# A change to a kernel

A Trainium2 kernel in Tile for eight cores. Each change is traced through the code before it is run; then its result is given, and at the end why.

## The inputs

From the reference program:

~~~python
D_MODEL = 4096
BATCH = 1
SEQ = 256
DEPTH = 1
MEM_LEN = 256
HEAD_DIM = 128
DIL_GROUPS = ((128, 1), (512, 4), (2048, 16))
ATTN_WIDTH = 3 * D_MODEL // 8
CONV_WIDTH = 3 * D_MODEL // 8
XATTN_WIDTH = D_MODEL // 4
MIX_WIDTH = ATTN_WIDTH + CONV_WIDTH + XATTN_WIDTH
N_ATTN_HEADS = ATTN_WIDTH // HEAD_DIM
HEADS_PER_DIL = N_ATTN_HEADS // len(DIL_GROUPS)
N_XATTN_HEADS = 4
XATTN_HEAD_DIM = XATTN_WIDTH // N_XATTN_HEADS
CONV_K = 3
IN_COLS = 4 * ATTN_WIDTH + 4 * CONV_WIDTH + 2 * XATTN_WIDTH
BLOCK = 128
ROPE_THETA = 10000.0
EPS = 1e-6
NEG_INF = -1e30
kernel_name = "hybrid_dilated_conv_memory_layer"
_drawn_inputs = setup_float32
def setup_float32(seed: int = 0) -> dict:
    key = jax.random.key(0)
    ks = jax.random.split(key, 10)
    f32 = jnp.float32
    x = jax.random.normal(ks[0], (BATCH, SEQ, D_MODEL), f32)
    mem = jax.random.normal(ks[1], (BATCH, MEM_LEN, D_MODEL), f32)
    pre_norm = 1.0 + 0.05 * jax.random.normal(ks[2], (DEPTH, D_MODEL), f32)
    w_in = jax.random.normal(ks[3], (DEPTH, D_MODEL, IN_COLS), f32) * D_MODEL ** -0.5
    conv_w = jax.random.normal(ks[4], (DEPTH, CONV_K, CONV_WIDTH), f32) * CONV_K ** -0.5
    mem_norm = 1.0 + 0.05 * jax.random.normal(ks[5], (DEPTH, D_MODEL), f32)
    w_mem_kv = jax.random.normal(ks[6], (DEPTH, D_MODEL, 2 * XATTN_WIDTH), f32) * D_MODEL ** -0.5
    w_out = jax.random.normal(ks[7], (DEPTH, MIX_WIDTH, D_MODEL), f32) * MIX_WIDTH ** -0.5
    post_norm = 1.0 + 0.05 * jax.random.normal(ks[8], (DEPTH, D_MODEL), f32)
    return {"x": x, "mem": mem, "pre_norm": pre_norm, "w_in": w_in, "conv_w": conv_w,
            "mem_norm": mem_norm, "w_mem_kv": w_mem_kv, "w_out": w_out,
            "post_norm": post_norm}
def setup_float32(seed=0):
    import zlib
    import numpy as np
    out = dict(_drawn_inputs(seed))
    spreads = {}
    factors = {'mem_norm': 8.0}
    for name, (base, spread) in spreads.items():
        noise = np.random.default_rng([zlib.crc32(name.encode()), seed]).standard_normal(out[name].shape)
        drawn = base * np.exp(spread * noise) if base else spread * noise
        out[name] = __import__('jax').numpy.asarray(drawn.astype(out[name].dtype))
    for name, factor in factors.items():
        out[name] = (out[name] * factor).astype(out[name].dtype)
    return out
def setup_inputs():
    return {k: jnp.asarray(v).astype(jnp.bfloat16) for k, v in setup_float32(0).items()}
~~~

## The kernel

This version passes the check below. Lines that stand in the diff are not repeated here, as marked.

~~~python
# ... lines 1 to 3 stand in the diff
from concourse.libnrt import (
    PhysicalAddress,
    get_dma_mask_from_physical,
    logical_to_physical_core_id,
)
BF = mybir.dt.bfloat16
F32 = mybir.dt.float32
ALU = mybir.AluOpType
ACTF = mybir.ActivationFunctionType
AX = mybir.AxisListType
POOL = mybir.EngineType.Pool
EPS = 1e-6
D = 4096
# ... lines 17 to 25 stand in the diff
        inv = 1.0 / (10000.0 ** (np.arange(half, dtype=np.float64) / half))
        ang = inv[:, None] * np.asarray(pos, np.float64)[None, :]
        return np.cos(ang), np.sin(ang)
    pos = np.arange(S)
    c, s = cs(64, pos)
    ca = np.concatenate([c, c], 0)
    sa = np.concatenate([-s, s], 0)
# ... lines 33 to 43 stand in the diff
    for h in range(2):
        i = np.arange(128)[:, None] + 128 * h
        for g, dil in enumerate((1, 4, 16)):
            d = i - j
            ok = (d >= 0) & (d % dil == 0) & (d // dil <= 128)
            out[h, :, g, :] = np.where(ok, 0.0, -1e30)
    return out.reshape(2, 128, 3 * S)
def _arm_targets(arm):
    node = arm.node_id_4
# ... lines 53 to 65 stand in the diff
    mem = ins["mem"][0]
    w_in = ins["w_in"][0]
    w_mkv = ins["w_mem_kv"][0]
    w_out = ins["w_out"][0]
    conv_w = ins["conv_w"][0]
    pre = ins["pre_norm"]
    memn = ins["mem_norm"]
    post = ins["post_norm"]
# ... lines 74 to 96 stand in the diff
        psum = es.enter_context(tc.psum_pool(name="ps", bufs=6))
# ... lines 98 to 259 stand in the diff
                    nc.tensor.matmul(
                        acc1[u // 2][:, u % 2, :],
                        lhsT=w1[c][:, k, u * 128 : (u + 1) * 128],
                        rhs=xT[:, kk, :],
                        start=(kk == 0 and u % 2 == 0),
# ... lines 265 to 281 stand in the diff
            r = one.tile([128, 2], F32, name=nm + "r")
            nc.vector.reciprocal(r[:], v[:])
            bps = psum_t.tile([128, S], F32, name="tp")
            for t in range(2):
                rb = one.tile([128, 128], F32, name="rb")
                nc.vector.tensor_copy(rb[:], r[:, t : t + 1].to_broadcast([128, 128]))
                nc.tensor.matmul(
                    bps[:, t * 128 : (t + 1) * 128], lhsT=rb[:], rhs=identf[:],
                    start=True, stop=True,
                )
# ... lines 292 to 309 stand in the diff
            nc.vector.tensor_tensor(
                out=t2[0:64, :], in0=acc(u)[64:128, :], in1=tab[0:64, 1, :], op=ALU.mult
            )
# ... lines 313 to 323 stand in the diff
                t2 = work.tile([128, S], F32, name="t2")
                nc.vector.tensor_tensor(out=t1[:], in0=p, in1=cos, op=ALU.mult)
                nc.vector.tensor_tensor(out=t2[:], in0=q, in1=sin, op=ALU.mult)
                nc.gpsimd.tensor_tensor(out=outs_[o], in0=th(t1[:]), in1=th(t2[:]), op=op)
# ... lines 328 to 435 stand in the diff
        sc = one.tile([128, 3, S], F32, name="sc")
        sps0 = psum.tile([128, 2, S], F32, name="acc")
        sps1 = psum.tile([128, 2, S], F32, name="acc")
        sps = [sps0[:, 0, :], sps0[:, 1, :], sps1[:, 0, :]]
        for g in range(3):
            for t in range(2):
                nc.tensor.matmul(
                    sps[g][:, t * 128 : (t + 1) * 128], lhsT=q3[:, g, :], rhs=k4[:, t, g, :],
                    start=True, stop=True, skip_group_check=True,
                )
        mask3 = mask[:].rearrange("p (g s) -> p g s", g=3)
        for g in range(3):
            nc.vector.scalar_tensor_tensor(
                out=sc[:, g, :], in0=sps[g], scalar=128.0**-0.5, in1=mask3[:, g, :],
                op0=ALU.mult, op1=ALU.add,
            )
        def softmax(sc_ap, n, scale, nm):
            nmx = one.tile([128, 1], F32, name=nm + "nmx")
            nc.vector.tensor_reduce(nmx[:], sc_ap, axis=AX.X, op=ALU.max, negate=True)
            if scale != 1.0:
                nc.vector.tensor_scalar(nmx[:], nmx[:], scale, None, op0=ALU.mult)
            p = one.tile([128, n], BF, name=nm + "p")
            ssum = one.tile([128, 1], F32, name=nm + "sum")
            nc.scalar.activation(
                p[:], sc_ap, ACTF.Exp, bias=nmx[:], scale=scale, accum_out=ssum[:]
            )
            rs = one.tile([128, 1], F32, name=nm + "rs")
            nc.vector.reciprocal(rs[:], ssum[:])
            dg = one.tile([128, 128], BF, name=nm + "dg")
            nc.vector.tensor_scalar(dg[:], ident[:], rs[:], None, op0=ALU.mult)
            return p, dg
        p, dg = softmax(sc[:].rearrange("p g s -> p (g s)"), 3 * S, 1.0, "a")
        vps = psum_t.tile([128, 6, 128], BF, name="tp")
        for t in range(2):
            for g in range(3):
                nc.tensor.transpose(vps[:, t * 3 + g, :], v4[:, t, g, :], ident[:])
        vt = one.tile([128, 6, 128], BF, name="vt")
        nc.vector.tensor_copy(vt[:], vps[:])
        pT = one.tile([128, 6, 128], BF, name="pT")
        for half in range(2):
            pps = psum.tile([128, 3, 128], F32, name="acc")
            for b in range(3):
                blk = half * 3 + b
                nc.tensor.matmul(
                    pps[:, b, :], lhsT=p[:, blk * 128 : (blk + 1) * 128], rhs=dg[:],
                    start=True, stop=True, skip_group_check=True,
                )
            nc.scalar.copy(pT[:, half * 3 : half * 3 + 3, :], pps[:])
        ops = psum.tile([128, 3, 128], F32, name="acc")
        for g in range(3):
            for t in range(2):
                nc.tensor.matmul(
                    ops[:, g, :], lhsT=vt[:, t * 3 + g, :], rhs=pT[:, g * 2 + t, :],
                    start=(t == 0), stop=(t == 1), skip_group_check=True,
                )
        zz = one.tile([128, 5, 128], F32, name="zz")
        zcat = can1[:, 1920:2304].rearrange("p (g s) -> p g s", g=3)
        nc.scalar.activation(zz[:, 0:3, :], zcat, ACTF.Tanh, scale=0.5)
        zxc = cZX.rearrange("p (g s) -> p g s", g=2)
        nc.scalar.activation(zz[:, 3:5, :], zxc, ACTF.Tanh, scale=0.5)
        nc.vector.scalar_tensor_tensor(
            out=zz[:, 0:3, :], in0=zz[:, 0:3, :], scalar=1.0, in1=zcat, op0=ALU.add, op1=ALU.mult
        )
        nc.vector.scalar_tensor_tensor(
# ... lines 500 to 508 stand in the diff
        xps = psum.tile([128, S], F32, name="acc")
        for t in range(2):
            for u in range(2):
                nc.tensor.matmul(
                    xps[:, t * 128 : (t + 1) * 128], lhsT=qx[:, u, :], rhs=mk[:, t, u, :],
                    start=(u == 0), stop=(u == 1), skip_group_check=True,
                )
        px, dgx = softmax(xps[:], S, 256.0**-0.5, "x")
        mvps = psum_t.tile([128, 4, 128], BF, name="tp")
        for t in range(2):
            for u in range(2):
                nc.tensor.transpose(mvps[:, t * 2 + u, :], mv[:, t, u, :], ident[:])
        mvt = one.tile([128, 4, 128], BF, name="mvt")
        nc.vector.tensor_copy(mvt[:], mvps[:])
        pxps = psum.tile([128, 2, 128], F32, name="acc")
        for t in range(2):
            nc.tensor.matmul(
                pxps[:, t, :], lhsT=px[:, t * 128 : (t + 1) * 128], rhs=dgx[:],
                start=True, stop=True, skip_group_check=True,
            )
        pxT = one.tile([128, 2, 128], BF, name="pxT")
        nc.scalar.copy(pxT[:], pxps[:])
        oxps = psum.tile([128, 2, 128], F32, name="acc")
        for u in range(2):
            for t in range(2):
                nc.tensor.matmul(
                    oxps[:, u, :], lhsT=mvt[:, t * 2 + u, :], rhs=pxT[:, t, :],
# ... lines 536 to 631 stand in the diff
                out=msg[:, 513:514], in0=pss[:], in1=msg[:, 512:513], op=ALU.subtract
            )
            fin = finall[:, t]
            inc = cc.remote_dma_broadcast_einops(
                fin, msg[:], remote_sem=cc.sems[t], repeat="R p s -> S p R s"
            )
            cc.wait_inc(cc.sems[t], inc, acquire=[fin])
            parts = fin[:, :, 512:514]
            v = work.tile([128, 1], F32, name="fv")
            nc.vector.tensor_reduce(v[:], parts, axis=AX.XY, op=ALU.add)
            nc.vector.tensor_scalar(v[:], v[:], 1.0 / D, EPS, op0=ALU.mult, op1=ALU.add)
# ... lines 643 to 649 stand in the diff
                    scalar=v[:],
                    in1=xn[:, t, hf * 2048 : (hf + 1) * 2048].rearrange("p (r c) -> p r c", r=4),
                    op0=ALU.mult,
                    op1=ALU.add,
                )
                nc.sync.dma_start(
                    out=out[t * 128 : (t + 1) * 128, hf * 2048 : (hf + 1) * 2048],
                    in_=ot[:].rearrange("p r c -> p (r c)"),
                )
        ces.close()
~~~

## The check

Each version is built for the chip and then run in the instruction-level simulator with its race detector on. The run must end, and the outputs must be finite and agree with the reference within bounds. A version can fail by a data race, a semaphore race, a deadlock, NaN or inf, wrong values, a read of memory that it has not written, or a refusal by the build. The simulator fills memory that was never written with NaN and refuses most reads of bytes that still belong to an earlier tile. Tile gives a tile its slot at its first write; tiles of one tag take their slots in the order in which the code first writes them, while other ready work may be reordered; a deadlock over slots is found when the kernel is built. The race detector takes semaphore waits and drains, with what follows from them, as order. Queue order serves between TensorE's matmuls and transposes, except in the row-tile case below; on another engine it does not order a compute instruction's write after an earlier compute instruction's read, whatever the distance. It also counts as data races, when nothing orders them, two engines on one PSUM bank and 32-partition quadrant, reads included; two matmuls from different row tiles of one tiling mode into one bank and quadrant; and two Pool instructions in which different Q7 cores both read or both write the same 16 partitions, the cores being counted from each operand's start partition. A wait on an engine's compute instruction covers its earlier compute instructions. Most reads of SBUF or PSUM bytes last written under another tensor's name are refused, padding included.

## Change 1, to the kernel above

~~~diff
--- before.py
+++ after.py
@@ -1,3 +1,5 @@
+from contextlib import ExitStack
+import ml_dtypes
 import numpy as np
 import concourse.bass as bass
 from concourse import mybir
@@ -17,9 +19,12 @@
 S = 256
 KT = 32
 def input_shard_spec():
+    chip = ("core_a", "core_b", "hbm")
     return {
-        "w_out": (None, None, ("core_a", "core_b", "hbm")),
-        "post_norm": (None, ("core_a", "core_b", "hbm")),
+        "w_out": (None, None, chip),
+        "post_norm": (None, chip),
+        "mem": (None, None, chip),
+        "mem_norm": (None, chip),
     }
 def _rope_tables():
     def cs(half, pos):
@@ -33,11 +38,13 @@
     cx, sx = cs(128, pos + S)
     cm, sm = cs(128, pos)
     one, zero = np.ones((128, S)), np.zeros((128, S))
-    per_h = [
+    per_m = [
         np.stack([ca, sa, cx, sx, one, zero]),
-        np.stack([ca, sa, one, zero, cm, sm]),
+        np.stack([ca, sa, cx, sx, one, zero]),
+        np.stack([one, zero, one, zero, cm, sm]),
+        np.stack([one, zero, one, zero, cm, sm]),
     ]
-    return np.stack(per_h).astype(np.float32)
+    return np.stack(per_m).astype(np.float32)
 def _masks():
     out = np.zeros((2, 128, 3, S), np.float32)
     j = np.arange(S)[None, :]
@@ -53,13 +60,22 @@
     r = arm.logical % 8
     chip = arm.logical - r
     got = {}
-    for q in (r, r ^ 1):
-        ph = logical_to_physical_core_id(chip + q, node, trn_type="TRN2")
+    for q in range(4):
+        ph = logical_to_physical_core_id(chip + r - r % 4 + q, node, trn_type="TRN2")
         got[q] = (
             PhysicalAddress.from_phys(ph),
             get_dma_mask_from_physical(int(arm) % 128, ph),
         )
     return r, got
+def _split_engines(masks, counts):
+    taken, got = 0, []
+    for mask, n in zip(masks, counts):
+        free = [e for e in range(16) if mask >> e & 1 and not taken >> e & 1][:n]
+        assert len(free) == n, (masks, counts)
+        m = sum(1 << e for e in free)
+        taken |= m
+        got.append(m)
+    return got
 def kernel(tc, ins, outs):
     nc = tc.nc
     x = ins["x"][0]
@@ -74,23 +90,16 @@
     out = outs[0][0]
     groups = [list(range(8))]
     rope_d = nc.inline_tensor(_rope_tables(), name="rope_tabs")
-    import ml_dtypes
     mask_d = nc.inline_tensor(_masks().astype(ml_dtypes.bfloat16), name="mask_tabs")
     ident_np = np.eye(128, dtype=np.float32)
     identf_d = nc.inline_tensor(ident_np, name="ident_f")
     ident_d = nc.inline_tensor(ident_np.astype(ml_dtypes.bfloat16), name="ident_b")
-    sel_np = np.zeros((2, 128, 2), np.float32)
-    sel_np[0, :, 0] = 1.0
-    sel_np[1, :, 0] = 0.5
-    sel_np[1, :, 1] = 0.5
-    sel_d = nc.inline_tensor(sel_np, name="sel_tab")
     def core_idx(eng):
         pid = eng.partition_id()
-        return pid, eng.snap(pid // 2), eng.snap(pid % 2)
-    from contextlib import ExitStack
+        return pid, eng.snap(pid // 4), eng.snap(pid % 4), eng.snap(pid % 2)
     with ExitStack() as es:
         consts = es.enter_context(tc.sbuf_pool(name="consts", bufs=1))
-        wpool = es.enter_context(tc.sbuf_pool(name="wts", bufs=7))
+        wpool = es.enter_context(tc.sbuf_pool(name="wts", bufs=10))
         big = es.enter_context(tc.sbuf_pool(name="big", bufs=1))
         work = es.enter_context(tc.sbuf_pool(name="work", bufs=2))
         one = es.enter_context(tc.sbuf_pool(name="one", bufs=1))
@@ -98,162 +107,133 @@
         psum_t = es.enter_context(tc.psum_pool(name="pst", bufs=2))
         can1 = one.tile([128, 2816], BF, name="can1")
         can2 = one.tile([128, 2, 2, 2, 128], BF, name="can2")
-        can3 = one.tile([128, 258], BF, name="can3")
-        yAt = one.tile([128, 8, 6, 128], BF, name="yAt")
-        yBt = one.tile([128, 8, S], BF, name="yBt")
-        yAall, yBall = yAt[:], yBt[:]
+        ySall = one.tile([128, 8, 3, 128], BF, name="ySall")
+        yXall = one.tile([128, 8, 2, 128], BF, name="yXall")
+        yTall = one.tile([128, 8, S], BF, name="yTall")
+        yHall = one.tile([128, 8, S], BF, name="yHall")
+        mTall = big.tile([128, 8, 1028], BF, name="mTall", tag="mT")
         ces = ExitStack()
         cc = ces.enter_context(
             tc.collective(
                 replica_groups=groups,
-                shared_outs=[can1[:], can2[:], can3[:], yAall, yBall],
-                sems=5,
-            )
-        )
-        pid_s, i_s, h_s = core_idx(nc.sync)
-        pid_a, i_a, h_a = core_idx(nc.scalar)
+                shared_outs=[t[:] for t in (can1, can2, ySall, yXall, yTall, yHall, mTall)],
+                sems=7,
+            )
+        )
+        pid_s, s_s, m_s, h_s = core_idx(nc.sync)
+        pid_a, s_a, m_a, h_a = core_idx(nc.scalar)
         ident = consts.tile([128, 128], BF, name="ident")
-        identf = consts.tile([128, 128], F32, name="identf")
         nc.scalar.dma_start(out=ident[:], in_=ident_d[:, :])
         gam = consts.tile([128, 128], BF, name="gam")
         nc.vector.memset(gam[:], 0.0)
         nc.scalar.dma_start(out=gam[0:32, :], in_=pre[0].rearrange("(j p) -> j p", p=128))
-        nc.scalar.dma_start(out=gam[32:64, :], in_=memn[0].rearrange("(j p) -> j p", p=128))
-        nc.scalar.dma_start(
-            out=gam[64:67, :], in_=conv_w[:, bass.ds(i_a * 384 + h_a * 128, 128)]
-        )
-        nc.scalar.dma_start(
-            out=gam[96:99, :], in_=conv_w[:, bass.ds(i_a * 384 + 256, 128)]
-        )
-        nc.scalar.dma_start(out=identf[:], in_=identf_d[:, :])
-        rope = consts.tile([128, 6, S], F32, name="rope")
-        nc.scalar.dma_start(
-            out=rope[:], in_=rope_d[bass.ds(h_a, 1)].rearrange("o t p s -> p (o t) s")
-        )
-        mask = consts.tile([128, 3 * S], BF, name="mask")
-        nc.scalar.dma_start(
-            out=mask[:], in_=mask_d[bass.ds(h_a, 1)].rearrange("o p s -> p (o s)")
-        )
-        sel = consts.tile([128, 2], F32, name="sel")
-        nc.scalar.dma_start(
-            out=sel[:], in_=sel_d[bass.ds(h_a, 1)].rearrange("o p s -> p (o s)")
-        )
-        gpost = consts.tile([128, 512], BF, name="gpost")
-        nc.scalar.dma_start(out=gpost[:], in_=post[0:1, :].partition_broadcast(128))
+        nc.scalar.dma_start(out=gam[32:36, :], in_=memn[0].rearrange("(j p) -> j p", p=128))
+        nc.scalar.dma_start(out=gam[64:67, :], in_=conv_w[:, bass.ds(pid_a * 192, 128)])
+        nc.scalar.dma_start(out=gam[96:99, 0:64], in_=conv_w[:, bass.ds(pid_a * 192 + 128, 64)])
         xn = big.tile([128, 2, D], BF, name="xn")
-        mn = big.tile([128, 2, D], BF, name="mn", tag="mn")
+        mn = one.tile([128, 2, 512], BF, name="mn", tag="mn")
         x_v = x.rearrange("(t p) d -> p t d", p=128)
         m_v = mem.rearrange("(t p) d -> p t d", p=128)
-        wa = w_in[:, 0:6144].rearrange(
-            "(kt p) (a hh g i d) -> p kt a hh g i d", p=128, a=2, hh=2, g=3, i=4
-        )
-        wx = w_in[:, 12288:14336].rearrange(
-            "(kt p) (hh i d) -> p kt hh i d", p=128, hh=2, i=4
-        )
-        wm = w_mkv.rearrange("(kt p) (hh i d) -> p kt hh i d", p=128, hh=2, i=4)
+        wa = w_in[:, 0:6144].rearrange("(kt p) (m g s c) -> p kt m g s c", p=128, m=4, g=3, s=2)
+        wx = w_in[:, 12288:14336].rearrange("(kt p) (q s b c) -> p kt q s b c", p=128, q=2, s=2, b=2)
+        wm = w_mkv.rearrange("(kt p) (q s b c) -> p kt q s b c", p=128, q=2, s=2, b=2)
         wc = w_in[:, 6144:12288].rearrange("(kt p) (s c) -> p kt s c", p=128, s=4)
         wo = w_out.rearrange("(kt p) c -> p kt c", p=128)
+        mq_s = nc.sync.snap(m_s // 2)
+        identf = consts.tile([128, 128], F32, name="identf")
+        tab = consts.tile([128, 6, S], F32, name="rope")
+        mask = consts.tile([128, 3 * S], BF, name="mask")
+        gpost = consts.tile([128, 512], BF, name="gpost")
         w1 = []
         for c in range(8):
             nc.sync.dma_start(
                 out=xn[:, :, c * 512 : (c + 1) * 512], in_=x_v[:, :, c * 512 : (c + 1) * 512]
             )
+            if c == 1:
+                nc.sync.dma_start(out=mn[:], in_=m_v)
             w = wpool.tile([128, 4, 1024], BF, name="w")
             ks = slice(4 * c, 4 * c + 4)
-            for k in range(4):
-                kk = 4 * c + k
-                for a in range(2):
-                    nc.sync.dma_start(
-                        out=w[:, k, a * 384 : (a + 1) * 384].rearrange(
-                            "p (g d) -> p g d", g=3
-                        ),
-                        in_=wa[:, kk, a, bass.ds(h_s, 1), :, bass.ds(i_s, 1), :].rearrange(
-                            "p o g i d -> p (o g) (i d)"
-                        ),
-                    )
+            for g in range(3):
+                nc.sync.dma_start(
+                    out=w[:, :, g * 256 : (g + 1) * 256],
+                    in_=wa[:, ks, bass.ds(m_s, 1), g, bass.ds(s_s, 1), :].rearrange(
+                        "p k o i d -> p k (o i d)"
+                    ),
+                )
             nc.sync.dma_start(
                 out=w[:, :, 768:1024],
-                in_=wx[:, ks, bass.ds(h_s, 1), bass.ds(i_s, 1), :].rearrange(
-                    "p k o i d -> p k (o i d)"
-                ),
+                in_=wx[
+                    :, ks, bass.ds(mq_s, 1), bass.ds(s_s, 1), bass.ds(h_s, 1), :
+                ].rearrange("p k o i b d -> p k (o i b d)"),
             )
             w1.append(w)
-        for c in range(2):
-            nc.sync.dma_start(
-                out=mn[:, :, c * 2048 : (c + 1) * 2048],
-                in_=m_v[:, :, c * 2048 : (c + 1) * 2048],
-            )
+            if c == 3:
+                nc.scalar.dma_start(out=identf[:], in_=identf_d[:, :])
+                nc.sync.dma_start(
+                    out=tab[:], in_=rope_d[bass.ds(m_s, 1)].rearrange("o t p s -> p (o t) s")
+                )
+        nc.sync.dma_start(
+            out=mask[:], in_=mask_d[bass.ds(h_s, 1)].rearrange("o p s -> p (o s)")
+        )
         w2 = []
         for c in range(2):
             w = wpool.tile([128, 16, 256], BF, name="w")
             nc.sync.dma_start(
                 out=w[:],
                 in_=wm[
-                    :, 16 * c : 16 * c + 16, bass.ds(1 - h_s, 1), bass.ds(i_s, 1), :
-                ].rearrange("p k o i d -> p k (o i d)"),
+                    :, 16 * c : 16 * c + 16, bass.ds(1 - mq_s, 1), bass.ds(s_s, 1),
+                    bass.ds(h_s, 1), :,
+                ].rearrange("p k o i b d -> p k (o i b d)"),
             )
             w2.append(w)
         w3 = []
-        for c in range(2):
-            w = wpool.tile([128, 16, 2, 128], BF, name="w")
-            for s in range(2):
+        k0 = 0
+        while k0 < KT:
+            n = min(5, KT - k0)
+            w = wpool.tile([128, n, 4, 192], BF, name="w")
+            for s in range(4):
                 nc.sync.dma_start(
-                    out=w[:, :, s, :],
-                    in_=wc[
-                        :,
-                        16 * c : 16 * c + 16,
-                        bass.ds(2 * s + h_s, 1),
-                        bass.ds(i_s * 384 + 256, 128),
-                    ].rearrange("p k o d -> p k (o d)"),
+                    out=w[:, :, s, :], in_=wc[:, k0 : k0 + n, s, bass.ds(pid_s * 192, 192)]
                 )
             w3.append(w)
-        w4 = []
+            k0 += n
+        nc.sync.dma_start(out=gpost[:], in_=post[0:1, :].partition_broadcast(128))
+        w5 = []
+        cv = w_out[1536:3072].rearrange("(r q) c -> q r c", q=192)
+        ch = w_out[1536:3072].rearrange("(j e q) c -> e q j c", e=2, q=192)
         for c in range(4):
-            w = wpool.tile([128, 8, 4, 128], BF, name="w")
-            for s, sec in enumerate((0, 2, 3, 1)):
-                nc.sync.dma_start(
-                    out=w[:, :, s, :],
-                    in_=wc[
-                        :, 8 * c : 8 * c + 8, sec, bass.ds(i_s * 384 + h_s * 128, 128)
-                    ],
-                )
-            w4.append(w)
-        w5 = []
-        for c in (0, 3, 1, 2):
             w = wpool.tile([128, 8, 512], BF, name="w")
-            nc.sync.dma_start(out=w[:], in_=wo[:, 8 * c : 8 * c + 8, :])
-            w5.append((c, w))
-        w5 = dict(w5)
+            if c == 0:
+                nc.sync.dma_start(out=w[:], in_=wo[:, 0:8, :])
+            elif c == 1:
+                nc.sync.dma_start(out=w[:, 0:4], in_=wo[:, 8:12, :])
+                nc.sync.dma_start(out=w[:, 4:8], in_=wo[:, 24:28, :])
+            elif c == 2:
+                nc.sync.dma_start(out=w[:, 0:4], in_=wo[:, 28:32, :])
+                nc.sync.dma_start(out=w[0:64, 4:8], in_=ch[0, 128:192])
+                nc.sync.dma_start(out=w[64:128, 4:8], in_=ch[1, 128:192])
+            else:
+                nc.sync.dma_start(out=w[:], in_=cv[0:128])
+            w5.append(w)
         gps = psum_t.tile([128, 128], BF, name="tp")
         nc.tensor.transpose(gps[:], gam[:], ident[:])
         gT = consts.tile([128, 128], F32, name="gT")
         nc.vector.tensor_copy(gT[:], gps[:])
         xT = big.tile([128, KT, S], BF, name="xT")
-        mT = big.tile([128, KT, S], BF, name="mT")
-        def transpose_in(src, dst, goff, c, eng):
+        def transpose_in(src, c0, dst, g):
             tp = psum_t.tile([128, 4, S], BF, name="tp")
             for k in range(4):
                 for t in range(2):
-                    col = (4 * c + k) * 128
+                    col = c0 + k * 128
                     nc.tensor.transpose(
                         tp[:, k, t * 128 : (t + 1) * 128], src[:, t, col : col + 128], ident[:]
                     )
-            g = gT[:, goff + 4 * c : goff + 4 * c + 4]
-            if eng == "v":
-                nc.vector.tensor_tensor(
-                    out=dst[:, 4 * c : 4 * c + 4, :],
-                    in0=tp[:],
-                    in1=g.unsqueeze(2).to_broadcast([128, 4, S]),
-                    op=ALU.mult,
-                )
-            else:
-                for k in range(4):
-                    nc.scalar.activation(
-                        dst[:, 4 * c + k, :], tp[:, k, :], ACTF.Copy, scale=g[:, k : k + 1]
-                    )
+            nc.vector.tensor_tensor(
+                out=dst, in0=tp[:], in1=g.unsqueeze(2).to_broadcast([128, 4, S]), op=ALU.mult
+            )
         acc1 = [psum.tile([128, 2, S], F32, name="acc") for _ in range(4)]
         for c in range(8):
-            transpose_in(xn, xT, 0, c, "v")
+            transpose_in(xn, c * 512, xT[:, 4 * c : 4 * c + 4, :], gT[:, 4 * c : 4 * c + 4])
             for k in range(4):
                 kk = 4 * c + k
                 for u in range(8):
@@ -265,17 +245,26 @@
                         stop=(kk == KT - 1),
                         skip_group_check=True,
                     )
-        def rstd_bcast(src, nm):
-            sp = one.tile([128, 2, 4], F32, name=nm + "sp")
-            for c in range(4):
+            if c == 1:
+                mmsg = one.tile([128, 1028], BF, name="mmsg")
+                transpose_in(
+                    mn, 0, mmsg[:, 0:1024].rearrange("p (k s) -> p k s", k=4), gT[:, 32:36]
+                )
+                ms = one.tile([128, 2], F32, name="ms")
                 for t in range(2):
                     junk = one.tile([128, 1024], BF, name="junk")
                     nc.scalar.activation(
-                        junk[:], src[:, t, c * 1024 : (c + 1) * 1024], ACTF.Square,
-                        accum_out=sp[:, t, c : c + 1],
+                        junk[:, 0:512], mn[:, t, :], ACTF.Square, accum_out=ms[:, t : t + 1]
                     )
-            ss = one.tile([128, 2], F32, name=nm + "ss")
-            nc.vector.tensor_reduce(ss[:], sp[:], axis=AX.X, op=ALU.add)
+                nc.vector.tensor_copy(mmsg[:, 1024:1026], ms[:])
+                nc.vector.tensor_tensor(
+                    out=mmsg[:, 1026:1028], in0=ms[:], in1=mmsg[:, 1024:1026], op=ALU.subtract
+                )
+                inc = cc.remote_dma_broadcast_einops(
+                    mTall[:], mmsg[:], remote_sem=cc.sems[0], repeat="R p s -> S p R s"
+                )
+                cc.wait_inc(cc.sems[0], inc, acquire=[mTall[:]])
+        def rstd_bcast(ss, nm):
             v = one.tile([128, 2], F32, name=nm + "v")
             nc.vector.tensor_scalar(v[:], ss[:], 1.0 / D, EPS, op0=ALU.mult, op1=ALU.add)
             nc.scalar.activation(v[:], v[:], ACTF.Sqrt)
@@ -292,18 +281,29 @@
             rbc = one.tile([128, S], F32, name=nm + "rbc")
             nc.vector.tensor_copy(rbc[:], bps[:])
             return rbc
-        rx = rstd_bcast(xn, "x")
-        tab = rope
+        xsp = one.tile([128, 2, 4], F32, name="xsp")
+        for c in range(4):
+            for t in range(2):
+                junk = one.tile([128, 1024], BF, name="junk")
+                nc.scalar.activation(
+                    junk[:], xn[:, t, c * 1024 : (c + 1) * 1024], ACTF.Square,
+                    accum_out=xsp[:, t, c : c + 1],
+                )
+        xss = one.tile([128, 2], F32, name="xss")
+        nc.vector.tensor_reduce(xss[:], xsp[:], axis=AX.X, op=ALU.add)
+        rx = rstd_bcast(xss, "x")
         for q in range(4):
-            nc.gpsimd.tensor_tensor(out=tab[:, q, :], in0=rope[:, q, :], in1=rx[:], op=ALU.mult)
-        mR = one.tile([128, 2, 3, 128], BF, name="mR")
-        mV = one.tile([128, 2, 3, 128], BF, name="mV")
+            nc.gpsimd.tensor_tensor(out=tab[:, q, :], in0=tab[:, q, :], in1=rx[:], op=ALU.mult)
+        r2 = one.tile([128, S], F32, name="r2")
+        nc.gpsimd.tensor_tensor(out=r2[:], in0=rx[:], in1=rx[:], op=ALU.mult)
+        mR = one.tile([128, 2, 2, 3, 128], BF, name="mR")
         mX = one.tile([128, 2, 2, 128], BF, name="mX")
         def th(ap):
             return ap.rearrange("p (t s) -> p t s", t=2)
         def acc(u):
             return acc1[u // 2][:, u % 2, :]
-        for u in range(3):
+        for u in range(6):
+            g, a = divmod(u, 2)
             t1 = work.tile([128, S], F32, name="t1")
             t2 = work.tile([128, S], F32, name="t2")
             nc.vector.tensor_tensor(out=t1[:], in0=acc(u), in1=tab[:, 0, :], op=ALU.mult)
@@ -313,11 +313,7 @@
             nc.vector.tensor_tensor(
                 out=t2[64:128, :], in0=acc(u)[0:64, :], in1=tab[64:128, 1, :], op=ALU.mult
             )
-            nc.gpsimd.tensor_tensor(out=mR[:, :, u, :], in0=th(t1[:]), in1=th(t2[:]), op=ALU.add)
-        for u in range(3):
-            nc.vector.tensor_tensor(
-                out=mV[:, :, u, :], in0=th(acc(3 + u)), in1=th(rx[:]), op=ALU.mult
-            )
+            nc.gpsimd.tensor_tensor(out=mR[:, a, :, g, :], in0=th(t1[:]), in1=th(t2[:]), op=ALU.add)
         def rope_pair(a0, a1, cos, sin, outs_):
             for o, (p, q, op) in enumerate(((a0, a1, ALU.subtract), (a1, a0, ALU.add))):
                 t1 = work.tile([128, S], F32, name="t1")
@@ -328,108 +324,77 @@
         rope_pair(
             acc(6), acc(7), tab[:, 2, :], tab[:, 3, :], [mX[:, :, 0, :], mX[:, :, 1, :]]
         )
-        def split_engines(mask, counts, taken):
-            got = []
-            for n in counts:
-                free = [e for e in range(16) if mask >> e & 1 and not taken >> e & 1][:n]
-                assert len(free) == n, (mask, counts, taken)
-                m = sum(1 << e for e in free)
-                taken |= m
-                got.append(m)
-            return got, taken
-        def pair_exchange(dst_tile, moves, recv):
+        def group_exchange(dst_tile, moves, recv):
             for arm in tc.SwitchCoreId([POOL], n=256):
                 r, tgt = _arm_targets(arm)
-                taken = 0
-                tr = []
-                for q, lst in ((r, moves(r % 2)[0]), (r ^ 1, moves(r % 2)[1])):
-                    pa, mask = tgt[q]
-                    ms, taken = split_engines(mask, [n for _, _, n in lst], taken)
-                    for (d_, s_, _), m in zip(lst, ms):
-                        tr.append(
-                            bass.RemoteDMATransfer(
-                                dma_engine_mask=m,
-                                srcs=[s_],
-                                dsts=[bass.Dst(d_, rid=pa.rid, pnc=pa.pnc, write_sem=recv.sem)],
-                                alu_op=bass.HOSTGEN_ALU_COPY,
-                            )
+                lst = moves(r % 4)
+                ms = _split_engines([tgt[q][1] for q, *_ in lst], [n for *_, n in lst])
+                cc.remote_dma_fused(
+                    [
+                        bass.RemoteDMATransfer(
+                            dma_engine_mask=m,
+                            srcs=[s_],
+                            dsts=[
+                                bass.Dst(
+                                    d_, rid=tgt[q][0].rid, pnc=tgt[q][0].pnc, write_sem=recv.sem
+                                )
+                            ],
+                            alu_op=bass.HOSTGEN_ALU_COPY,
                         )
-                cc.remote_dma_fused(tr)
+                        for (q, d_, s_, _), m in zip(lst, ms)
+                    ]
+                )
             cc.wait_inc(recv, 16, acquire=[dst_tile[:]])
         cQ, cK, cV = can1[:, 0:384], can1[:, 384:1152], can1[:, 1152:1920]
         cZ, cQX, cZX = can1[:, 1920:2304], can1[:, 2304:2560], can1[:, 2560:2816]
-        def f(ap):
+        def f2(ap):
             return ap.rearrange("p a b -> p (a b)")
         def f3(ap):
             return ap.rearrange("p a b c -> p (a b c)")
-        def moves1(h):
-            if h == 0:
-                return tuple(
-                    [(cV, f3(mV[:]), 4), (cQ, f(mR[:, t]), 2), (cQX, f(mX[:, t]), 2)]
-                    for t in (0, 1)
-                )
-            return tuple(
-                [(cK, f3(mR[:]), 4), (cZ, f(mV[:, t]), 2), (cZX, f(mX[:, t]), 2)]
-                for t in (1, 0)
-            )
-        pair_exchange(can1, moves1, cc.sems[0])
-        rm = rstd_bcast(mn, "m")
+        def moves1(m):
+            lst = []
+            for q in range(4):
+                a, h = divmod(q, 2)
+                if m in (1, 2):
+                    lst.append((q, cK if m == 1 else cV, f3(mR[:, a]), 3))
+                else:
+                    lst.append((q, cQ if m == 0 else cZ, f2(mR[:, a, h]), 3))
+            for h in range(2):
+                lst.append((2 * (m % 2) + h, cQX if m < 2 else cZX, f2(mX[:, h]), 2))
+            return lst
+        group_exchange(can1, moves1, cc.sems[1])
+        mss = one.tile([128, 2], F32, name="mss")
+        nc.vector.tensor_reduce(
+            mss[:],
+            mTall[:, :, 1024:1028].rearrange("p r (a t) -> p t r a", t=2),
+            axis=AX.XY,
+            op=ALU.add,
+        )
+        rm = rstd_bcast(mss, "m")
         for q in range(4, 6):
-            nc.gpsimd.tensor_tensor(out=tab[:, q, :], in0=rope[:, q, :], in1=rm[:], op=ALU.mult)
+            nc.gpsimd.tensor_tensor(out=tab[:, q, :], in0=tab[:, q, :], in1=rm[:], op=ALU.mult)
         acc2 = psum.tile([128, 2, S], F32, name="acc")
-        for c in range(8):
-            transpose_in(mn, mT, 32, c, "v" if c % 2 else "a")
-            for k in range(4):
-                kk = 4 * c + k
-                for u in range(2):
-                    nc.tensor.matmul(
-                        acc2[:, u, :],
-                        lhsT=w2[kk // 16][:, kk % 16, u * 128 : (u + 1) * 128],
-                        rhs=mT[:, kk, :],
-                        start=(kk == 0 and u == 0),
-                        stop=(kk == KT - 1),
-                        skip_group_check=True,
-                    )
-        mM = one.tile([128, 2, 2, 128], BF, name="mM")
+        for kk in range(KT):
+            for u in range(2):
+                nc.tensor.matmul(
+                    acc2[:, u, :],
+                    lhsT=w2[kk // 16][:, kk % 16, u * 128 : (u + 1) * 128],
+                    rhs=mTall[:, kk // 4, (kk % 4) * S : (kk % 4 + 1) * S],
+                    start=(kk == 0 and u == 0),
+                    stop=(kk == KT - 1),
+                    skip_group_check=True,
+                )
+        mM = one.tile([128, 2, 2, 128], BF, name="mM", tag="mn")
         rope_pair(
             acc2[:, 0, :], acc2[:, 1, :], tab[:, 4, :], tab[:, 5, :],
             [mM[:, :, 0, :], mM[:, :, 1, :]],
         )
-        def moves2(h):
-            d_ = f3(can2[:, 1 - h])
-            return ([(d_, f3(mM[:]), 8)], [(d_, f3(mM[:]), 8)])
-        pair_exchange(can2, moves2, cc.sems[1])
-        acc3 = psum.tile([128, 2, S], F32, name="acc")
-        for kk in range(KT):
-            for u in range(2):
-                nc.tensor.matmul(
-                    acc3[:, u, :],
-                    lhsT=w3[kk // 16][:, kk % 16, u, :],
-                    rhs=xT[:, kk, :],
-                    start=(kk == 0 and u == 0),
-                    stop=(kk == KT - 1),
-                    skip_group_check=True,
-                )
-        bz = one.tile([128, S], F32, name="bz")
-        nc.vector.tensor_tensor(out=bz[:], in0=acc3[:, 1, :], in1=rx[:], op=ALU.mult)
-        tz = one.tile([128, S], F32, name="tz")
-        nc.scalar.activation(tz[:], bz[:], ACTF.Tanh, scale=0.5)
-        nc.vector.tensor_scalar(
-            tz[:], tz[:], sel[:, 1:2], sel[:, 0:1], op0=ALU.mult, op1=ALU.add
-        )
-        nc.vector.tensor_tensor(out=bz[:], in0=bz[:], in1=tz[:], op=ALU.mult)
-        nc.vector.tensor_tensor(out=bz[:], in0=bz[:], in1=rx[:], op=ALU.mult)
-        pr = one.tile([128, 2 + S], BF, name="pr")
-        nc.vector.memset(pr[:, 0:2], 0.0)
-        nc.vector.tensor_tensor(out=pr[:, 2 : 2 + S], in0=acc3[:, 0, :], in1=bz[:], op=ALU.mult)
-        def moves3(h):
-            if h == 0:
-                return tuple([(can3[:, 0:130], pr[:, 128 * t : 128 * t + 130], 8)] for t in (0, 1))
-            return tuple(
-                [(can3[:, 130:258], pr[:, 2 + 128 * t : 130 + 128 * t], 8)] for t in (1, 0)
-            )
-        pair_exchange(can3, moves3, cc.sems[2])
-        yA = one.tile([128, 6, 128], BF, name="yA")
+        def moves2(m):
+            d_ = f3(can2[:, 1 - m // 2])
+            return [(2 * (m % 2) + h, d_, f3(mM[:]), 8) for h in range(2)]
+        group_exchange(can2, moves2, cc.sems[2])
+        yS = one.tile([128, 3, 128], BF, name="yS")
+        yX = one.tile([128, 2, 128], BF, name="yX")
         q3 = cQ.rearrange("p (g s) -> p g s", g=3)
         k4 = cK.rearrange("p (t g s) -> p t g s", t=2, g=3)
         v4 = cV.rearrange("p (t g s) -> p t g s", t=2, g=3)
@@ -500,9 +465,13 @@
             out=zz[:, 3:5, :], in0=zz[:, 3:5, :], scalar=1.0, in1=zxc, op0=ALU.add, op1=ALU.mult
         )
         nc.vector.scalar_tensor_tensor(
-            out=yA[:, 0:3, :], in0=ops[:], scalar=0.5, in1=zz[:, 0:3, :],
+            out=yS[:], in0=ops[:], scalar=0.5, in1=zz[:, 0:3, :],
             op0=ALU.mult, op1=ALU.mult,
         )
+        inc = cc.remote_dma_broadcast_einops(
+            ySall[:], yS[:], remote_sem=cc.sems[3], repeat="R p j s -> S p R j s"
+        )
+        cc.wait_inc(cc.sems[3], inc, acquire=[ySall[:]])
         mk = can2[:, 0]
         mv = can2[:, 1]
         qx = cQX.rearrange("p (u s) -> p u s", u=2)
@@ -536,96 +505,118 @@
                     start=(t == 0), stop=(t == 1), skip_group_check=True,
                 )
         nc.vector.scalar_tensor_tensor(
-            out=yA[:, 3:5, :], in0=oxps[:], scalar=0.5, in1=zz[:, 3:5, :],
+            out=yX[:], in0=oxps[:], scalar=0.5, in1=zz[:, 3:5, :],
             op0=ALU.mult, op1=ALU.mult,
         )
-        def conv3(src, n, cwt, dst):
-            tmp = one.tile([128, S], F32, name="cv")
-            nc.vector.tensor_scalar(tmp[:, 0:n], src[:, 0:n], cwt[:, 0:1], None, op0=ALU.mult)
+        inc = cc.remote_dma_broadcast_einops(
+            yXall[:], yX[:], remote_sem=cc.sems[4], repeat="R p j s -> S p R j s"
+        )
+        cc.wait_inc(cc.sems[4], inc, acquire=[yXall[:]])
+        def conv3(src, ps, cwt, nm):
+            t_ = one.tile([128, S], F32, name="ccv")
+            tmp = t_[ps]
+            nc.vector.tensor_scalar(tmp, src[ps, 0:S], cwt[ps, 0:1], None, op0=ALU.mult)
+            for j in (1, 2):
+                nc.vector.scalar_tensor_tensor(
+                    out=tmp, in0=src[ps, j : j + S], scalar=cwt[ps, j : j + 1], in1=tmp,
+                    op0=ALU.mult, op1=ALU.add,
+                )
+            return tmp
+        def conv_out(u, b, c, z, ps, zps, cwt, y, nm):
+            zs = one.tile([128, S], F32, name="czs")
+            nc.vector.tensor_tensor(out=zs[zps, :], in0=z, in1=rx[zps, :], op=ALU.mult)
+            zt = one.tile([128, S], F32, name="czt")
+            nc.scalar.activation(zt[zps, :], zs[zps, :], ACTF.Tanh, scale=0.5)
+            zr = one.tile([128, S], F32, name="czr")
+            nc.gpsimd.tensor_tensor(out=zr[zps, :], in0=zs[zps, :], in1=rx[zps, :], op=ALU.mult)
+            us = one.tile([128, S], F32, name="cus")
+            nc.vector.tensor_tensor(out=us[ps, :], in0=u, in1=r2[ps, :], op=ALU.mult)
+            cu = one.tile([128, 2 + S], F32, name="ccu")
+            nc.gpsimd.memset(cu[:, 0:2], 0.0)
+            nc.vector.tensor_tensor(out=cu[ps, 2 : 2 + S], in0=c, in1=us[ps, :], op=ALU.mult)
+            bz = one.tile([128, S], F32, name="cbz")
             nc.vector.scalar_tensor_tensor(
-                out=tmp[:, 0:n], in0=src[:, 1 : n + 1], scalar=cwt[:, 1:2], in1=tmp[:, 0:n],
-                op0=ALU.mult, op1=ALU.add,
-            )
+                out=bz[ps, :], in0=zt[zps, :], scalar=1.0, in1=zr[zps, :],
+                op0=ALU.add, op1=ALU.mult,
+            )
+            nc.vector.tensor_tensor(out=bz[ps, :], in0=b, in1=bz[ps, :], op=ALU.mult)
+            cv_ = conv3(cu, ps, cwt, nm + "cv")
             nc.vector.scalar_tensor_tensor(
-                out=dst, in0=src[:, 2 : n + 2], scalar=cwt[:, 2:3], in1=tmp[:, 0:n],
-                op0=ALU.mult, op1=ALU.add,
-            )
-        c3 = one.tile([128, 128], F32, name="c3")
-        conv3(can3, 128, gT[:, 96:99], c3[:])
-        nc.vector.tensor_tensor(out=yA[:, 5, :], in0=c3[:], in1=can3[:, 130:258], op=ALU.mult)
-        inc = cc.remote_dma_broadcast_einops(
-            yAall, yA[:], remote_sem=cc.sems[3], repeat="R p j s -> S p R j s"
-        )
-        cc.wait_inc(cc.sems[3], inc, acquire=[yAall])
-        accu = psum.tile([128, 2, S], F32, name="acc")
-        accz = psum.tile([128, 2, S], F32, name="acc")
-        dst4 = [accu[:, 0, :], accu[:, 1, :], accz[:, 0, :], accz[:, 1, :]]
-        for u in range(4):
-            for kk in range(KT):
-                nc.tensor.matmul(
-                    dst4[u],
-                    lhsT=w4[kk // 8][:, kk % 8, u, :],
+                out=y, in0=cv_, scalar=0.5, in1=bz[ps, :], op0=ALU.mult, op1=ALU.mult
+            )
+        wH = big.tile([128, KT, 4, 64], BF, name="wH", tag="mT")
+        for c, w in enumerate(w3):
+            n = min(5, KT - 5 * c)
+            nc.vector.tensor_copy(wH[:, 5 * c : 5 * c + n], w[:, :, :, 128:192])
+        lo, hi, full = slice(0, 64), slice(64, 128), slice(0, 128)
+        acc3 = [psum.tile([128, 2, S], F32, name="acc") for _ in range(2)]
+        for kk in range(KT):
+            for u in range(4):
+                nc.tensor.matmul(
+                    acc3[u // 2][:, u % 2, :],
+                    lhsT=w3[kk // 5][:, kk % 5, u, 0:128],
                     rhs=xT[:, kk, :],
-                    start=(kk == 0),
+                    start=(kk == 0 and u % 2 == 0),
                     stop=(kk == KT - 1),
                     skip_group_check=True,
                 )
-        r2 = one.tile([128, S], F32, name="r2")
-        nc.gpsimd.tensor_tensor(out=r2[:], in0=rx[:], in1=rx[:], op=ALU.mult)
-        us = one.tile([128, S], F32, name="us")
-        nc.vector.tensor_tensor(out=us[:], in0=dst4[0], in1=r2[:], op=ALU.mult)
-        cu = one.tile([128, 2 + S], F32, name="cu")
-        nc.vector.memset(cu[:, 0:2], 0.0)
-        nc.vector.tensor_tensor(out=cu[:, 2 : 2 + S], in0=dst4[1], in1=us[:], op=ALU.mult)
-        cc4 = one.tile([128, S], F32, name="cc4")
-        conv3(cu, S, gT[:, 64:67], cc4[:])
-        nc.vector.tensor_tensor(out=cc4[:], in0=cc4[:], in1=rx[:], op=ALU.mult)
-        zs = one.tile([128, S], F32, name="zs")
-        nc.vector.tensor_tensor(out=zs[:], in0=dst4[2], in1=rx[:], op=ALU.mult)
-        zt = one.tile([128, S], F32, name="zt")
-        nc.scalar.activation(zt[:], zs[:], ACTF.Tanh, scale=0.5)
-        nc.vector.scalar_tensor_tensor(
-            out=zs[:], in0=zt[:], scalar=1.0, in1=zs[:], op0=ALU.add, op1=ALU.mult
-        )
-        nc.vector.scalar_tensor_tensor(
-            out=zs[:], in0=zs[:], scalar=0.5, in1=cc4[:], op0=ALU.mult, op1=ALU.mult
-        )
-        yB = one.tile([128, S], BF, name="yB")
-        nc.vector.tensor_tensor(out=yB[:], in0=dst4[3], in1=zs[:], op=ALU.mult)
+        yT = one.tile([128, S], BF, name="yT")
+        conv_out(
+            acc3[0][:, 0, :], acc3[0][:, 1, :], acc3[1][:, 0, :], acc3[1][:, 1, :],
+            full, full, gT[:, 64:67], yT[:], "T",
+        )
         inc = cc.remote_dma_broadcast_einops(
-            yBall, yB[:], remote_sem=cc.sems[4], repeat="R p s -> S p R s"
-        )
-        cc.wait_inc(cc.sems[4], inc, acquire=[yBall])
+            yTall[:], yT[:], remote_sem=cc.sems[5], repeat="R p s -> S p R s"
+        )
+        cc.wait_inc(cc.sems[5], inc, acquire=[yTall[:]])
+        acc4 = psum.tile([128, 2, S], F32, name="acc")
+        for kk in range(KT):
+            for u in range(2):
+                nc.tensor.matmul(
+                    acc4[:, u, :],
+                    lhsT=wH[:, kk, 2 * u : 2 * u + 2, :].rearrange("p s c -> p (s c)"),
+                    rhs=xT[:, kk, :],
+                    start=(kk == 0 and u == 0),
+                    stop=(kk == KT - 1),
+                    skip_group_check=True,
+                )
+        yH = one.tile([128, S], BF, name="yH")
+        conv_out(
+            acc4[lo, 0, :], acc4[hi, 0, :], acc4[lo, 1, :], acc4[hi, 1, :],
+            lo, hi, gT[:, 96:99], yH[lo, :], "H",
+        )
+        inc = cc.remote_dma_broadcast_einops(
+            yHall[lo], yH[lo, :], remote_sem=cc.sems[6], repeat="R p s -> S p R s"
+        )
+        cc.wait_inc(cc.sems[6], inc, acquire=[yHall[lo]])
+        pairs = yHall[:].rearrange("p (j e) s -> p j e s", e=2)
+        nc.vector.tensor_copy(pairs[hi, :, 0, :], pairs[lo, :, 1, :])
         ces.close()
-        finall = big.tile([128, 2, 8, 514], BF, name="finall", tag="mn")
+        finall = big.tile([128, 2, 8, 514], BF, name="finall", tag="mT")
         ces = ExitStack()
         cc = ces.enter_context(
             tc.collective(replica_groups=groups, shared_outs=[finall[:]], sems=2)
         )
         for t in range(2):
             po = psum.tile([128, 512], F32, name="acc")
+            tk = slice(t * 128, (t + 1) * 128)
             order = []
             for kt in range(12):
-                order.append((kt, yAall[:, 2 * (kt % 4) + t, kt // 4, :]))
-            for kt in range(24, 32):
-                i, u = divmod(kt - 24, 2)
-                order.append((kt, yAall[:, 2 * i + t, 3 + u, :]))
-            for i in range(4):
-                order.append((12 + 3 * i + 2, yAall[:, 2 * i + t, 5, :]))
-            for i in range(4):
-                for hh in range(2):
-                    order.append(
-                        (12 + 3 * i + hh, yBall[:, 2 * i + hh, t * 128 : (t + 1) * 128])
-                    )
-            for n, (kt, lhsT) in enumerate(order):
-                nc.tensor.matmul(
-                    po[:], lhsT=lhsT, rhs=w5[kt // 8][:, kt % 8, :],
-                    start=(n == 0), stop=(n == 31),
+                order.append((kt // 8, kt % 8, ySall[:, 2 * (kt % 4) + t, kt // 4, :]))
+            for kt in range(8):
+                order.append((1 + kt // 4, (4 + kt) % 8, yXall[:, 2 * (kt // 2) + t, kt % 2, :]))
+            for r in range(8):
+                order.append((3, r, yTall[:, r, tk]))
+            for j in range(4):
+                order.append((2, 4 + j, pairs[:, j, 0, tk]))
+            for n, (c, k, lhsT) in enumerate(order):
+                nc.tensor.matmul(
+                    po[:], lhsT=lhsT, rhs=w5[c][:, k, :], start=(n == 0), stop=(n == 31)
                 )
             msg = work.tile([128, 514], BF, name="msg")
-            sqj = one.tile([128, 512], BF, name="sqj")
+            sqj = one.tile([128, 1024], BF, name="junk")
             pss = work.tile([128, 1], F32, name="pss")
-            nc.scalar.activation(sqj[:], po[:], ACTF.Square, accum_out=pss[:])
+            nc.scalar.activation(sqj[:, 0:512], po[:], ACTF.Square, accum_out=pss[:])
             nc.vector.tensor_tensor(out=msg[:, 0:512], in0=po[:], in1=gpost[:], op=ALU.mult)
             nc.vector.tensor_copy(msg[:, 512:513], pss[:])
             nc.vector.tensor_tensor(
@@ -643,7 +634,7 @@
             nc.scalar.activation(v[:], v[:], ACTF.Sqrt)
             nc.vector.reciprocal(v[:], v[:])
             for hf in range(2):
-                ot = work.tile([128, 4, 512], BF, name="ot")
+                ot = wpool.tile([128, 4, 512], BF, name="w")
                 nc.vector.scalar_tensor_tensor(
                     out=ot[:],
                     in0=fin[:, 4 * hf : 4 * hf + 4, 0:512],
~~~

### Trace

**Step 1. The hunks in order.**
- Imports move up. `mem` and `mem_norm` become sharded eight ways.
- `_rope_tables` grows to four tables. `_arm_targets` covers four cores. `_split_engines` becomes a global function.
- `sel` goes. `core_idx` yields pid, s=pid//4, m=pid%4, h=pid%2. `wts` has 10 slots.
- Shared outs become can1, can2, ySall, yXall, yTall, yHall and mTall (tag `mT`), with 7 semaphores.
- The loads of gam, mn and w1/w2/w3/w5 are re-cut.
- At `c == 1` each core broadcasts its mem slice into mTall.
- Exchanges run over four cores. Conv runs as 128+64 channels with `wH` (tag `mT`) and a new `conv_out`.
- The output loop is re-ordered. `junk` and `ot` share tags.

**Step 2. SBUF, in bytes per partition, small tiles at 32.**
- consts: 256+256+512+6144+1536+1024+512 = 10240.
- big: 16384 + 16448 (`mT`) + 16384 = 49216.
- wts: 10×8192 = 81920.
- work: 2×(1024+1024+1056+64) = 6336.
- one: shared tiles 26112; mn 2048, mmsg 2080, junk 2048, rb 512; xrbc, r2, mX and mrbc 4096; mR 3072; yS and yX 1280; sc 3072; ap, adg, vt, pT and zz 7424; xp, xdg, mvt and pxT 2304; six conv tiles 6144; ccu 1056; yT and yH 1024; fourteen small tiles 448. Together 62720.

The total is 210432 against 212992 (208 KiB), so it fits by 2560. With 128-byte padding it grows by roughly 2.2 KB and still fits.

**Step 3. Do the wts slots deadlock?** First writes run w1 (0–7), w2 (8–9), w3 (10–16, since 32 = 6×5+2), w5 (17–20), ot (21–24). w3[0] needs w1[0], freed by the first `acc1` matmuls. w5[0] needs w1[7]. w5[3], number 20, needs w3[0], freed by `acc3` and the `wH` copy. No load for those sits behind w5[3] on the sync queue. The last ot needs w3[4], freed earlier. There is no cycle.

**Step 4. First exchange counts.** For m=0, `moves1` gives q=0..3 three engines each, then q=0,1 two each: 12+4 = 16. Receiver q=2a+h takes Q, K, V and Z at 3 each, QX from m=a and ZX from m=2+a at 2 each, again 16, matching `cc.wait_inc(recv, 16, ...)`. `moves2` gives 8+8. What the masks contain, and how three engines share 128 partitions, lies outside the printed lines; the Trainium skill does not say.

**Step 5. Indices of attention.** Core pid = 4s+2a+h holds head i = 2s+a, so pid = 2i+h; the output reads `ySall[:, 2 * (kt % 4) + t, kt // 4, :]` with kt = 4g+i, which agrees. The tables for m=2,3 are one/zero, so V and Z pass through scaled by `rx`. For mem, `1 - mq_s` makes m=0,1 compute V with one/zero and m=2,3 compute K with cm/sm, landing in `can2[:, 1 - m // 2]`. These agree.

**Step 6. The mem message.** mmsg columns 0:1024, 1024:1026 and 1026:1028 are all written before sending. The reduction `"p r (a t) -> p t r a"` adds high and low parts over eight ranks per t. kk=0 reads rank 0, kk=17 reads rank 4 offset 256, kk=31 reads rank 7 offset 768, so the 4r+k order holds. mM takes mn's slot after mn's last read.

**Step 7. Tag `mT`: can wH overwrite mTall too soon?** mTall's last readers are the `acc2` matmuls and `mss`; the wH copies come later and wait for that slot. All eight incoming writes were awaited by `cc.wait_inc(cc.sems[0], ...)`. wH is written while mTall's collective is still open; whether `ces.close()` itself touches shared outs is not printed. finall comes after the close and after the `acc4` matmuls.

**Step 8. PSUM flags in conv.** In `acc3`, u=0 starts its bank and u=1 does not; the PSUM page says a cleared bit makes the next write overwrite, so u=1 begins correctly. The same holds for u=2/u=3 and for `acc4`. Sections 0..3 are u, b, c, z, matching both `conv_out` calls. The formula (tanh+1)·z·rx²·b·0.5·conv keeps the earlier product.

**Step 9. The 64-channel output.** For `lo`/`hi`, `bz` reads `zt[hi]` and `zr[hi]`, both starting at partition 64, so the Vector quadrant rule is kept. `pairs[hi, :, 0, :]` copies the odd ranks' rows, matching `ch[1, 128:192]`. Every row read by `pairs[:, j, 0, tk]` was written under yHall.

**Step 10. Pool instructions in `conv_out`.** Two stand next to each other:
`nc.gpsimd.tensor_tensor(out=zr[zps, :], in0=zs[zps, :], in1=rx[zps, :], op=ALU.mult)`
`nc.gpsimd.memset(cu[:, 0:2], 0.0)`
In the "T" call zps is 0:128, so cores 0–7 take partitions 0–127 in both. In the "H" call zps is 64:128. Counted from the operand's start, core 0 writes 64–79, core 1 80–95, core 2 96–111 and core 3 112–127. The memset starts at 0, so core 4 writes 64–79 and core 7 112–127. Different cores thus write the same 16-partition groups, four times over. Does anything order the two?

**Step 11. Looking for an order.** The tiles differ (`czr`, `ccu`), so no data dependency joins them. The H memset waits for the slot of the T `ccu`, that is, for T's Vector reads. The H `zr` waits for Vector's H `zs`. If `zr` goes first, the memset's wait is on T's reads, which precede `zr` and say nothing of its completion. If the memset goes first, `zr` waits on `zs`, which depends on `acc4` and `rx` and not on the memset; Vector meets the memset only when the convolution reads `cu[:, 0:2]`, later than `zs` in the code. The Trainium skill's GPSIMD page says consecutive Pool instructions are no barrier between Q7 cores, so queue position does not help. The pair stays unordered either way.

**Step 12. Earlier Pool work against H `zr`.** T's `zr` and memset are read by Vector before H `zs`, so the wait on `zs` covers them. Only the H pair is open. The bytes differ, so values would stay right; the check words this race by partitions and cores, not bytes.

**Step 13. Weighing.** Indices, counts, flags, slots and space close as far as printed. Engine masks and the open collective over the mT slot remain unseen. The standing fault is the H call's Pool pair: `zr[64:128]` from cores 0–3 against the full-height `cu` memset from cores 4–7, with no wait between. The forecast is a data race, with doubt left over whether the detector also wants common bytes.

Verdict before the run: it fails with a data race (chance of passing: 30 in 100).

### Result

The version passed the check.

## Why change 1 passed

A near version was refused by the build:

~~~text
ValueError: Not enough space for pool "one" with 70.28125 kb per partition, max_allocated=0 in MemoryType.SB. There was 47.59375 kb per partition left
Pool allocated at kernel.py:128
~~~

From that version to this one:

~~~diff
--- before.py
+++ after.py
@@ -100,5 +100,5 @@
     with ExitStack() as es:
         consts = es.enter_context(tc.sbuf_pool(name="consts", bufs=1))
-        wpool = es.enter_context(tc.sbuf_pool(name="wts", bufs=11))
+        wpool = es.enter_context(tc.sbuf_pool(name="wts", bufs=10))
         big = es.enter_context(tc.sbuf_pool(name="big", bufs=1))
         work = es.enter_context(tc.sbuf_pool(name="work", bufs=2))
@@ -132,5 +132,5 @@
         nc.scalar.dma_start(out=gam[96:99, 0:64], in_=conv_w[:, bass.ds(pid_a * 192 + 128, 64)])
         xn = big.tile([128, 2, D], BF, name="xn")
-        mn = one.tile([128, 2, 512], BF, name="mn")
+        mn = one.tile([128, 2, 512], BF, name="mn", tag="mn")
         x_v = x.rearrange("(t p) d -> p t d", p=128)
         m_v = mem.rearrange("(t p) d -> p t d", p=128)
@@ -385,5 +385,5 @@
                     skip_group_check=True,
                 )
-        mM = one.tile([128, 2, 2, 128], BF, name="mM")
+        mM = one.tile([128, 2, 2, 128], BF, name="mM", tag="mn")
         rope_pair(
             acc2[:, 0, :], acc2[:, 1, :], tab[:, 4, :], tab[:, 5, :],
@@ -514,5 +514,5 @@
         cc.wait_inc(cc.sems[4], inc, acquire=[yXall[:]])
         def conv3(src, ps, cwt, nm):
-            t_ = one.tile([128, S], F32, name=nm)
+            t_ = one.tile([128, S], F32, name="ccv")
             tmp = t_[ps]
             nc.vector.tensor_scalar(tmp, src[ps, 0:S], cwt[ps, 0:1], None, op0=ALU.mult)
@@ -524,16 +524,16 @@
             return tmp
         def conv_out(u, b, c, z, ps, zps, cwt, y, nm):
-            zs = one.tile([128, S], F32, name=nm + "zs")
+            zs = one.tile([128, S], F32, name="czs")
             nc.vector.tensor_tensor(out=zs[zps, :], in0=z, in1=rx[zps, :], op=ALU.mult)
-            zt = one.tile([128, S], F32, name=nm + "zt")
+            zt = one.tile([128, S], F32, name="czt")
             nc.scalar.activation(zt[zps, :], zs[zps, :], ACTF.Tanh, scale=0.5)
-            zr = one.tile([128, S], F32, name=nm + "zr")
+            zr = one.tile([128, S], F32, name="czr")
             nc.gpsimd.tensor_tensor(out=zr[zps, :], in0=zs[zps, :], in1=rx[zps, :], op=ALU.mult)
-            us = one.tile([128, S], F32, name=nm + "us")
+            us = one.tile([128, S], F32, name="cus")
             nc.vector.tensor_tensor(out=us[ps, :], in0=u, in1=r2[ps, :], op=ALU.mult)
-            cu = one.tile([128, 2 + S], F32, name=nm + "cu")
+            cu = one.tile([128, 2 + S], F32, name="ccu")
             nc.gpsimd.memset(cu[:, 0:2], 0.0)
             nc.vector.tensor_tensor(out=cu[ps, 2 : 2 + S], in0=c, in1=us[ps, :], op=ALU.mult)
-            bz = one.tile([128, S], F32, name=nm + "bz")
+            bz = one.tile([128, S], F32, name="cbz")
             nc.vector.scalar_tensor_tensor(
                 out=bz[ps, :], in0=zt[zps, :], scalar=1.0, in1=zr[zps, :],
@@ -615,7 +615,7 @@
                 )
             msg = work.tile([128, 514], BF, name="msg")
-            sqj = one.tile([128, 512], BF, name="sqj")
+            sqj = one.tile([128, 1024], BF, name="junk")
             pss = work.tile([128, 1], F32, name="pss")
-            nc.scalar.activation(sqj[:], po[:], ACTF.Square, accum_out=pss[:])
+            nc.scalar.activation(sqj[:, 0:512], po[:], ACTF.Square, accum_out=pss[:])
             nc.vector.tensor_tensor(out=msg[:, 0:512], in0=po[:], in1=gpost[:], op=ALU.mult)
             nc.vector.tensor_copy(msg[:, 512:513], pss[:])
@@ -635,5 +635,5 @@
             nc.vector.reciprocal(v[:], v[:])
             for hf in range(2):
-                ot = work.tile([128, 4, 512], BF, name="ot")
+                ot = wpool.tile([128, 4, 512], BF, name="w")
                 nc.vector.scalar_tensor_tensor(
                     out=ot[:],
~~~

Space is where this change could most easily have broken. The near version needed 70.28125 kb for pool `one` with 47.59375 kb left.

`bufs=10` drops one slot of 8192 bytes (`[128, 4, 1024]` BF). Taking `ot` out of `work` with `wpool.tile([128, 4, 512], BF, name="w")` drops two of 4096. That leaves 63.59375 kb.

Inside `one`, `tag="mn"` saves the 1024 bytes of `mM`, the names `ccv`, `czs`, `czt`, `czr`, `cus` and `cbz` save 6 × 1024, `ccu` saves 1056, and `junk` in place of `sqj` saves 1024. Together that is 9248 bytes, or 9.03125 kb, so `one` needs 61.25 kb. It fits by 2.34375 kb. Without the `bufs=10` edit or without the `ot` edit, 55.59375 kb would remain, too little (not run).

The sharing stays legal because each earlier tile's reads come before the next first write. `mn` is read by `transpose_in` and `Square` before `mM`. T's `cv_` goes into `y` before H's `ccv`. Each `ot` slot held an earlier `w3` tile, last read by `acc3` and the `wH` copies.

The rule comes from the message: a pool must fit in what is left.

The trace in hindsight. Step 11 turned a missing proof into a prediction: "The pair stays unordered either way." Its pair is `zr[zps, :]` on 64:128 and `nc.gpsimd.memset(cu[:, 0:2], 0.0)`. The passing version has both lines and no race was reported. No printed line was found that orders them. The check counts such a pair when nothing orders it, so the built schedule must have ordered the two; the run does not say by which wait. Step 11 tried direct dependencies only and fixed neither Pool's nor Vector's order, although other ready work may be reordered. The pass clears the pair only as built here; with nothing between them, two cores writing the same 16 partitions remain a data race in the check.

Step 2 reached the deciding risk and its verdict was right. Its total for `one`, 62720 bytes, is exactly the 61.25 kb that follows from the message. Only its limit of 212992 differs: its other pools plus the message's remainder give 212832. Its margin of 2560 should be 2400.

To carry over. When a change adds staging tiles to a nearly full SBUF, add up every pool by tag and check that no reused slot's last read depends on the first write that waits for that slot. A Pool pair for which no order was found on paper is a possible race, not a certain one, until the schedule's waits are known.
